# Two-layer trunk: gated recurrence, sparse attention and squared-ReLU MLPs

A Trainium2 kernel in Tile, and a series of changes to it. Each change is traced through the code, then its result is given.

The kernel keeps the residual stream in `xt` as eight chunks of [128, 256] and does its projections in F32R, with each fp32 operand split into a high and a low part by subtraction. Weight pieces stream in consumption order through five `raw_t` slots on the sync queue and are split into seven `hi_t`/`lo_t` slots. The recurrent layer and both MLPs are written in program order. The attention layer is registered as tasks in a `Plan`, whose `r` and `w` keys give each task its dependencies in registration order, and the tasks are then emitted one at a time, each after the tasks it depends on. Attention runs 16 heads through score, exponent, transpose and value stages over single-slot PSUM banks, and `pv` sums the value products of two heads, each in its own half of bank 7.

## The inputs

The reference program's inputs, by name, type and shape:

~~~text
x: float32 [1, 256, 1024]
norm_mix: float32 [2, 1024]
norm_ffn: float32 [2, 1024]
norm_final: float32 [1024]
rg_w_in: float32 [1, 1024, 2048]
rg_conv_w: float32 [1, 4, 1024]
rg_conv_b: float32 [1, 1024]
rg_w_a: float32 [1, 4, 256, 256]
rg_b_a: float32 [1, 1024]
rg_w_x: float32 [1, 4, 256, 256]
rg_b_x: float32 [1, 1024]
rg_lambda: float32 [1, 1024]
rg_w_out: float32 [1, 1024, 1024]
nsa_w_in: float32 [1, 1024, 2608]
nsa_b_gate: float32 [1, 48]
nsa_pe_k: float32 [1, 32, 64]
nsa_pe_v: float32 [1, 32, 64]
nsa_w1_k: float32 [1, 2048, 64]
nsa_w2_k: float32 [1, 64, 64]
nsa_w1_v: float32 [1, 2048, 64]
nsa_w2_v: float32 [1, 64, 64]
nsa_w_out: float32 [1, 1024, 1024]
mlp_w_up: float32 [2, 1024, 4096]
mlp_w_down: float32 [2, 4096, 1024]
~~~

## The kernel

This version passes the check below. Parts that the changes do not touch are left out, as marked.

~~~python
from contextlib import ExitStack
import numpy as np
import concourse.bass as bass
import concourse.tile as tile
from concourse import mybir
from concourse._compat import with_exitstack
F32 = mybir.dt.float32
F32R = mybir.dt.float32r
AF = mybir.ActivationFunctionType
OP = mybir.AluOpType
AX = mybir.AxisListType
PSUM = bass.MemoryType.PSUM
P = 128
S = 256
D = 1024
KC = D // P
NF = 32
NH = 16
NEG = -1e30
EPS = 1e-6
NVCOL = 560
NB = 15
NCP = 16
NRAW, NSPL = 5, 7
NPT, NTH = 3, 4
TSTAGE, FPS = 4.6, 3.2
CST = (1.0, 4.5, 9.0, 12.5)
SLACK = 0.12
V_GM, V_GF, V_GL = 0, 16, 32
V_CW, V_CB, V_BA, V_BX, V_LAM = 40, 72, 80, 88, 96
V_PEK, V_PEV, V_BG = 104, 120, 136
V_N = 184
C_ID, C_D0, C_D1, C_DC, C_MC, C_BM, C_QS, C_SL = 0, 128, 256, 512, 544, 576, 584, 592
C_N = 608
# ... lines 35 to 50 left out
def mlp_pieces(i):
    return [("up%d" % i, m) for m in range(NF)] + [("dn%d" % i, m * 4 + j) for m in range(8) for j in range(4)]
def piece_cols(name):
    return 2 * NVCOL if name == "v" else 1024
class Plan:
    def __init__(self, engines):
        self.engines, self.tasks, self.writer, self.readers = engines, [], {}, {}
    def add(self, eng, dur, fn=None, r=(), w=(), t=0.0, lag=0.15):
        if fn is None:
            eng, fn = eng, dur
        if isinstance(eng, str):
            eng = [(eng, dur, 0.0)]
        i, deps = len(self.tasks), set()
        for k in r:
            if k in self.writer:
                deps.add(self.writer[k])
            self.readers.setdefault(k, []).append(i)
        for k in w:
            deps.update(self.readers.pop(k, ()))
            if k in self.writer:
                deps.add(self.writer[k])
            self.writer[k] = i
        deps.discard(i)
        self.tasks.append((eng, fn, deps, t, lag))
    def emit(self):
# ... lines 76 to 85 left out
        while queue:
# ... lines 87 to 101 left out
            for u in users[i]:
                left[u] -= 1
                if not left[u]:
                    queue.append(u)
                    ready[u] = max(done[x][0] + (0.0 if e2 == "pe" == done[x][1] else self.tasks[x][4])
                                   for x in self.tasks[u][2] for e2 in (self.tasks[u][0][0][0],))
@with_exitstack
def trunk_kernel(ctx: ExitStack, tc: tile.TileContext, x_in, vec_in, const_in, w2_in, wts, out):
    nc = tc.nc
    ctx.enter_context(tc.manual_schedule())
    pe, dve, act, pool = nc.tensor, nc.vector, nc.scalar, nc.gpsimd
    consts = ctx.enter_context(tc.tile_pool(name="consts", bufs=1))
    xpool = ctx.enter_context(tc.tile_pool(name="xres", bufs=1))
    hpool = ctx.enter_context(tc.tile_pool(name="hsplit", bufs=1))
    wpool = ctx.enter_context(tc.tile_pool(name="weights", bufs=1))
    spool = ctx.enter_context(tc.tile_pool(name="stats", bufs=1))
    psum = ctx.enter_context(tc.tile_pool(name="psum", bufs=1, space=PSUM))
    def bank(i):
        return psum.tile([P, 512], F32, name="bank%d" % i, tag="bank%d" % i)
    def rotation(*ids):
        while True:
            for i in ids:
                yield bank(i)
    zrot = rotation(0, 1, 2, 3, 4, 5)
    zbank = lambda: next(zrot)[:, :S]
    order = weight_pieces()
    offs = np.concatenate([[0], np.cumsum([P * piece_cols(n) for n, _ in order])]).tolist()
    state = {"dma": 0, "split": 0, "lo": 0, "get": 0}
    WMAX = 2 * NVCOL
    LOOK = 6
    raw_t = [wpool.tile([P, WMAX], F32, name="raw%d" % i) for i in range(NRAW)]
    hi_t = [wpool.tile([P, WMAX], F32R, name="whi%d" % i) for i in range(NSPL)]
    lo_t = [wpool.tile([P, WMAX], F32R, name="wlo%d" % i) for i in range(NSPL)]
    def load(i, parts=1):
        n = piece_cols(order[i][0])
        src = wts[offs[i]:offs[i + 1]].rearrange("(p n) -> p n", p=P)
        for a in range(0, n, n // parts):
            nc.sync.dma_start(raw_t[i % NRAW][:, a:a + n // parts], src[:, a:a + n // parts])
    def issue(parts=1):
        if state["dma"] < len(order):
            load(state["dma"], parts)
            state["dma"] += 1
    def split_hi(eng=None):
        i = state["split"]
        if i >= len(order):
            return
        while state["dma"] <= min(i + 4, len(order) - 1):
            issue()
        n = piece_cols(order[i][0])
        (act.copy if eng is None else eng.tensor_copy)(hi_t[i % NSPL][:, :n], raw_t[i % NRAW][:, :n])
        state["split"] += 1
    def split_lo(eng=None):
        i = state["lo"]
        if i >= state["split"]:
            return
        n = piece_cols(order[i][0])
        hi, lo = hi_t[i % NSPL], lo_t[i % NSPL]
        (eng or dve).tensor_tensor(lo[:, :n], raw_t[i % NRAW][:, :n], hi[:, :n].bitcast(F32), op=OP.subtract)
        state["lo"] += 1
    deferred = []
    def later(fn):
        deferred.append(fn)
    def flush():
        todo, deferred[:] = deferred[:], []
        for fn in todo:
            fn()
    def tick(lo=None, hi=None, n=1):
        for i in range(max(n, 1)):
            more = n and state["split"] - state["get"] < LOOK
            if more:
                split_lo(lo)
# ... lines 173 to 176 left out
    def get(name, idx):
        i = state["get"]
        assert order[i] == (name, idx), (order[i], name, idx)
        state["get"] += 1
        assert state["lo"] > i
        return hi_t[i % NSPL], lo_t[i % NSPL]
    def mm3(ps, wh, wl, xh, xl, start, stop):
        pe.matmul(ps, wh, xh, start=start, stop=False)
        pe.matmul(ps, wh, xl, start=False, stop=False)
        pe.matmul(ps, wl, xh, start=False, stop=stop)
    epst = consts.tile([P, 1], F32, name="epst")
    dve.memset(epst, EPS)
    vec = consts.tile([P, V_N], F32, name="vec")
    xt = xpool.tile([P, KC, S], F32, name="xt")
    cst = consts.tile([P, C_N], F32, name="cst")
# ... lines 192 to 202 left out
    w2raw = consts.tile([64, 192], F32, name="w2raw")
    ones = consts.tile([P, 1], F32, name="ones")
    pool.memset(ones, 1.0)
    hh = hpool.tile([P, KC, S], F32R, name="hh")
    hl = hpool.tile([P, KC, S], F32R, name="hl")
    acc = spool.tile([P, S], F32, name="acc")
    rs = spool.tile([P, S], F32, name="rstd")
    rcol = spool.tile([P, 2], F32, name="rcol")
    dummy = spool.tile([P, 1], F32, name="dummy")
    sqs = [spool.tile([P, S], F32, name="sq%d" % i) for i in range(2)]
    def chunk_stats(m, eng="pool"):
# ... lines 214 to 221 left out
        if m:
            pool.tensor_tensor(acc, acc, dst, op=OP.add)
    def chunk_h(m, gcol, defer=False):
        g = vec[:, gcol + m:gcol + m + 1]
        act.activation(hh[:, m], xt[:, m], AF.Identity, scale=g)
        def lo():
            dve.scalar_tensor_tensor(hl[:, m], xt[:, m], g, hh[:, m].bitcast(F32), op0=OP.mult, op1=OP.subtract)
# ... lines 229 to 232 left out
    def stats_a(ps, srcs=None):
        srcs = srcs or (acc, sqs[1])
        for i in range(2):
            for j, t in enumerate(srcs):
                pe.matmul(ps[:, i:i + 1], t[:, i * P:(i + 1) * P], ones, start=(j == 0), stop=(j == len(srcs) - 1))
        act.activation(rcol, ps[:, 0:2], AF.Sqrt, bias=epst, scale=1.0 / D)
        dve.reciprocal(rcol, rcol)
    def stats_b(ps, copy=True):
        for i in range(2):
            pe.matmul(ps[:, i * P:(i + 1) * P], rcol[:, i:i + 1].to_broadcast([P, P]), ident, start=True, stop=True)
        if copy:
            act.copy(rs, ps[:, :S])
    def preload(func):
        act.activation(dummy, epst, func)
    def proj(z, name, idx, mid=None, at=3):
        wh, wl = get(name, idx)
        for k in range(KC):
            if mid and k == at:
                mid()
            w = slice(k * P, (k + 1) * P)
            mm3(z, wh[:, w], wl[:, w], hh[:, k], hl[:, k], k == 0, k == KC - 1)
    def residual(z, m):
        dve.tensor_tensor(xt[:, m], xt[:, m], z, op=OP.add)
    def split_first():
        hi, lo, r = hi_t[0], lo_t[0], raw_t[0]
        for a in (0, 512):
            w = slice(a, a + 512)
            dve.tensor_copy(hi[:, w], r[:, w])
            dve.tensor_tensor(lo[:, w], r[:, w], hi[:, w].bitcast(F32), op=OP.subtract)
            yield
        state["split"] = state["lo"] = 1
    with tc.tile_pool(name="x2", bufs=1) as x2p:
        x2 = x2p.tile([P, KC, S], F32, name="x2")
# ... lines 266 to 284 left out
    with ExitStack() as ph:
        rg = ph.enter_context(tc.tile_pool(name="rg", bufs=1))
        tmp = ph.enter_context(tc.tile_pool(name="rgtmp", bufs=2))
        lam = vec[:, V_LAM:V_LAM + 8]
        sp = rg.tile([P, 8], F32, name="sp")
        nsp = rg.tile([P, 8], F32, name="nsp")
        e8 = rg.tile([P, 8], F32, name="e8")
        s8 = rg.tile([P, 8], F32, name="s8")
        s2 = rg.tile([P, 8], F32, name="s2")
        ac = rg.tile([P, 8], F32, name="ac")
        NT = 9
# ... lines 296 to 298 left out
        hb = rg.tile([P, 16], F32, name="hb")
        pool.tensor_scalar(hb, vec[:, V_BA:V_BA + 16], 0.5, None, op0=OP.mult)
        def softplus_a():
            act.activation(e8, e8, AF.Exp, scale=-1.0)
            dve.tensor_scalar(s8, e8, 2.0, None, op0=OP.add)
            dve.reciprocal(s8, s8)
# ... lines 305 to 317 left out
        def rtile(d, key, name, bufs=8, dt=F32):
            d[key] = rg.tile([P, S], dt, name=name, tag=name, bufs=bufs)
            return d[key]
        def xb_mm(m, mid=None, at=3):
            z = zbank()
            proj(z, "in", 8 + m, mid, at)
            return z
        cw = lambda i, m: vec[:, V_CW + i * 8 + m:V_CW + i * 8 + m + 1]
        xps = {}
        def tap(m, i):
            dve.scalar_tensor_tensor(xb[m], xps[m][:, i:i + S], cw(i, m), xb[m], op0=OP.mult, op1=OP.add)
        def xb_step(m, z):
# ... lines 330 to 337 left out
            if m < 8:
                xps[m] = xp = tmp.tile([P, S + 3], F32, name="xp", tag="xp", bufs=3)
# ... lines 340 to 369 left out
        def lru_a(ms):
            a2 = {}
            for m in ms:
                a2[m] = tmp.tile([P, S], F32, name="a2", tag="a2", bufs=4)
                pool.tensor_tensor(a2[m], a_t[m], a_t[m], op=OP.mult)
            for m in ms:
                dve.scalar_tensor_tensor(t_t[m], a2[m], 1.0, t_t[m], op0=OP.add, op1=OP.mult)
        def lru_scan(ms):
            for m in ms:
                act.activation(t_t[m], t_t[m], AF.Sqrt, scale=0.25)
            for m in ms:
                dve.tensor_tensor(i_t[m], i_t[m], t_t[m], op=OP.mult)
            for m in ms:
                dve.tensor_tensor_scan(t_t[m], a_t[m], i_t[m], 0.0, op0=OP.mult, op1=OP.add)
        def y_chunk(m, eng=None, n=1):
            z = zbank()
            proj(z, "in", m)
            dve.tensor_tensor(rtile(y_t, m, "y"), z, rs, op=OP.mult)
            tick(eng, n=n)
# ... lines 389 to 450 left out
    def mlp(layer, epilogue):
        with ExitStack() as ph:
            up = ph.enter_context(tc.tile_pool(name="up%d" % layer, bufs=1))
            tmp = ph.enter_context(tc.tile_pool(name="mtmp%d" % layer, bufs=2))
            uh = [up.tile([P, S], F32R, name="uh", tag="uh", bufs=NF) for _ in range(NF)]
            ul = [up.tile([P, S], F32R, name="ul", tag="ul", bufs=NF) for _ in range(NF)]
            st = bank(6)
            def up_post(m, z):
                t = tmp.tile([P, S], F32, name="t", tag="t")
                dve.scalar_tensor_tensor(t, z, 0.0, rs, op0=OP.max, op1=OP.mult)
                u = tmp.tile([P, S], F32, name="u", tag="u")
                act.activation(u, t, AF.Square)
                act.activation(uh[m], t, AF.Square)
                later(lambda: dve.tensor_tensor(ul[m], u, uh[m].bitcast(F32), op=OP.subtract))
# ... lines 465 to 488 left out
    def to_mix(m):
        chunk_h(m, V_GM + 8, m < KC - 1)
        chunk_stats(m)
    mlp(0, to_mix)
    with ExitStack() as ph:
        at = ph.enter_context(tc.tile_pool(name="at", bufs=1))
        flush()
        plan = Plan({"pe": pe, "dve": dve, "act": act, "pool": pool, "sp": nc.sync})
        add = plan.add
        own_ = lambda hf: slice(hf * 64, hf * 64 + 64)
        many = lambda shape, dt, name, n: [at.tile(shape, dt, name="%s%d" % (name, i)) for i in range(n)]
        diff = lambda o, a, h: (lambda e: e.tensor_tensor(o, a, h.bitcast(F32), op=OP.subtract))
        copy = lambda o, a: (lambda e: e.copy(o, a))
        kh = at.tile([P, 4, 2 * S + NCP], F32R, name="kh")
        kl = at.tile([P, 4, 2 * S + NCP], F32R, name="kl")
        vhl = at.tile([P, 2, 2, 4, 2, 64], F32R, name="vhl")
        gts = at.tile([P, 2, NH, 3], F32, name="gts")
        gcm = at.tile([P, 4, 4, 2], F32, name="gcm")
        bhl = at.tile([P, 4, 4, 2, 64], F32R, name="bhl")
        osumt = at.tile([P, 2, S], F32, name="osum")
        osum = [osumt[:, i] for i in range(2)]
        identf = cst[:, C_ID:C_ID + P]
        idr = at.tile([P, P], F32R, name="idr")
        dmr = at.tile([P, P + S], F32R, name="dmr")
        NQ = 4
        sa, sb = many([P, S], F32R, "sa", NQ), many([P, S], F32R, "sb", NQ)
        oht, olt = (at.tile([P, 8 * S], F32R, name=n) for n in ("oh", "ol"))
        oh, ol = ([x[:, i * S:(i + 1) * S] for i in range(8)] for x in (oht, olt))
        ptt = at.tile([P, NPT * 6 * P], F32, name="pt")
        pts = [ptt[:, i * 6 * P:(i + 1) * 6 * P] for i in range(NPT)]
        ptht, ptlt = (at.tile([P, NTH * 3 * P], F32R, name=n) for n in ("pth", "ptl"))
        pth, ptl = ([x[:, i * 3 * P:(i + 1) * 3 * P] for i in range(NTH)] for x in (ptht, ptlt))
        tt = many([P, S], F32, "tt", 3)
        add("pool", 2.3, lambda e: e.memset(kl.bitcast(F32), 0.0), w=["kl"], t=-9)
        add("act", 0.2, copy(idr, identf), w=["idr"], t=1)
        add("act", 0.4, copy(dmr, cst[:, C_D0:C_D0 + P + S]), w=["dmr"], t=1)
        have = dict(state)
        piece_no = {n: i for i, n in enumerate(order)}
        seen = {"dma": have["dma"], "split": have["split"], "lo": have["lo"]}
        def w_dma(i, t):
            while seen["dma"] <= min(i, len(order) - 1):
                j = seen["dma"]
                seen["dma"] += 1
                add("sp", 1.5, lambda e, j=j: load(j), w=[("raw", j % NRAW)], t=t - 20 + j * 1e-3, lag=2.0)
        def w_split(i, t, lead=9.0):
            t -= lead
            w_dma(i, t)
            n = piece_cols(order[i][0])
            hi, lo, rw = hi_t[i % NSPL], lo_t[i % NSPL], raw_t[i % NRAW]
            if i >= seen["split"]:
                add([("act", 0.95, 0.0), ("dve", 1.1, 2.0)],
                    lambda e: (e.copy if e is act else e.tensor_copy)(hi[:, :n], rw[:, :n]),
                    r=[("raw", i % NRAW)], w=[("hi", i % NSPL)], t=t)
                seen["split"] = i + 1
            if i >= seen["lo"]:
                add([("pool", 2.3, 0.0), ("dve", 1.1, 2.0)], diff(lo[:, :n], rw[:, :n], hi[:, :n]),
                    r=[("raw", i % NRAW), ("hi", i % NSPL)], w=[("lo", i % NSPL)], t=t)
                seen["lo"] = i + 1
        pieces_used = []
        def weight(name, idx, t):
            i = piece_no[(name, idx)]
            if not pieces_used or pieces_used[-1] != i:
                assert i == have["get"] + len(pieces_used), (name, idx)
                pieces_used.append(i)
                w_split(i, t)
            return hi_t[i % NSPL], lo_t[i % NSPL], [("hi", i % NSPL), ("lo", i % NSPL)]
        zs = {}
        def zview(key, b, view):
            def get_():
                if key not in zs:
                    zs[key] = view(bank(b))
                return zs[key]
            return get_
        zcols = lambda tl: tl[:, :S]
        hkey = [("hh", k) for k in range(KC)]
        def proj_t(name, idx, b, t, step):
            wh, wl, wk = weight(name, idx, t)
            z = zview((name, idx), b, zcols)
            for i in range(4):
                def run(e, i=i):
                    for k in (2 * i, 2 * i + 1):
                        w = slice(k * P, (k + 1) * P)
                        mm3(z(), wh[:, w], wl[:, w], hh[:, k], hl[:, k], k == 0, k == KC - 1)
                add("pe", 0.655, run, r=wk + hkey[2 * i:2 * i + 2], w=[("ps", b)], t=t + i * step)
            return z, ("ps", b)
        def stats_t(t):
            st = zview("stats", 6, lambda x: x)
            def cols_(e):
                for i in range(2):
                    for j, s_ in enumerate((acc, sqs[1])):
                        e.matmul(st()[:, i:i + 1], s_[:, i * P:(i + 1) * P], ones, start=(j == 0), stop=(j == 1))
            def rows_(e):
                for i in range(2):
                    e.matmul(st()[:, i * P:(i + 1) * P], rcol[:, i:i + 1].to_broadcast([P, P]), ident,
                             start=True, stop=True)
            b6 = [("ps", 6)]
            add("pe", 0.3, cols_, r=["acc"], w=b6, t=t)
            add("act", 0.2, lambda e: e.activation(rcol, st()[:, 0:2], AF.Sqrt, bias=epst, scale=1.0 / D),
                r=b6 + ["tab"], w=["rcol"], t=t)
            add("dve", 0.1, lambda e: e.reciprocal(rcol, rcol), w=["rcol"], t=t)
            add("pe", 0.45, rows_, r=["rcol"], w=b6, t=t)
            add("act", 0.3, lambda e: e.copy(rs, st()[:, :S]), r=b6, w=["rs"], t=t)
        def table(func, t):
            add("act", 1.4, lambda e: e.activation(dummy, epst, func), w=["tab"], t=t)
        ACT_T = ["tab"]
# ... lines 594 to 621 left out
        def kkeys(g, br):
            return [("k", g, br), ("k", g, br, 1), ("k", g, br, 2)]
        pre = ph.enter_context(tc.tile_pool(name="ct", bufs=1))
        ZW = 62
# ... lines 626 to 632 left out
        w2h = pre.tile([64, 192], F32R, name="w2h")
        w2l = pre.tile([64, 192], F32R, name="w2l")
        cb = [pre.tile([64, 2], F32, name="cb%d" % i) for i in range(2)]
        hid = [pre.tile([64, 4, NCP], F32, name="hid%d" % i) for i in range(2)]
        hkh = pre.tile([64, 4 * NCP], F32R, name="hkh")
        hkl = pre.tile([64, 4 * NCP], F32R, name="hkl")
# ... lines 639 to 642 left out
        for i in range(2):
# ... lines 644 to 647 left out
            add("pool", 0.15, lambda e, i=i: e.memset(hid[i], 0.0), w=[("hid", i)], t=-5)
        def cproj(i, gp, b, t, step):
            z, zk = proj_t(("ck", "cv")[i], gp, b, t, step)
            t += 4 * step
            for hf in range(2):
                g = gp * 2 + hf
                own = own_(hf)
                dst = zfs[i][:, g * NB:(g + 1) * NB].rearrange("p n l -> p (n l)")
                for j in range(2):
                    add("dve", 0.34, lambda e, dst=dst, own=own, j=j: e.tensor_tensor(
                        dst[own_(j)], z()[own, j * 16:j * 16 + 240], rs[own, j * 16:j * 16 + 240], op=OP.mult),
                        r=[zk, "rs"], w=[("zf", i, g, j)], t=t + 0.1 * j)
        def csplit(i, t):
            keys = [("zf", i, g, j) for g in range(4) for j in range(2)] + [("zf", i, "p"), ("zf", i, "z")]
            add("act", 0.95, copy(zhs[i], zfs[i]), r=keys + zpt[i], w=[("zh", i)] + zok[i], t=t)
            add("dve", 1.1, diff(zls[i], zfs[i], zhs[i]), r=keys + zpt[i] + [("zh", i)], w=[("zl", i)] + zok[i], t=t)
        def hidden(i, b, t):
            wh, wl, wk = weight("w1k" if i == 0 else "w1v", 0, t)
            hp = zview(("hp", i), b, lambda x: x[:64])
            for q_ in range(4):
                def run(e, q_=q_):
                    for l in range(4 * q_, 4 * q_ + 4):
                        w = slice(l * 64, (l + 1) * 64)
                        mm3(hp()[:, :ZW], wh[:, w], wl[:, w], zhs[i][:, :, l], zls[i][:, :, l], l == 0, l == 15)
# ... lines 672 to 691 left out
        def vc_out(t):
# ... lines 693 to 698 left out
            o = zview("vco", 7, lambda x: x[:, :4 * 64].rearrange("p (a e) -> p a e", a=4))
            def run(e):
                for a in range(4):
                    lh, ll = (x[:, a].rearrange("p b f n -> p (b f n)") for x in (hvh, hvl))
                    mm3(o()[:, a], lh, ll, w2h[:, P:], w2l[:, P:], True, True)
# ... lines 704 to 711 left out
        def values(t):
# ... lines 713 to 715 left out
            for i in range(4):
                wh, wl, wk = weight("v", i, t + 2.8 * i)
                for kk in range(2):
                    k = 2 * i + kk
                    for h in range(2):
                        def run(e, wh=wh, wl=wl, k=k, kk=kk, h=h):
                            ts_ = slice(h * P, (h + 1) * P)
                            for b, c0 in enumerate((0, S + 48)):
                                ws = slice(kk * NVCOL + c0, kk * NVCOL + c0 + ncol[b])
                                ps = vz[h][b]()
                                e.matmul(ps, hh[:, k, ts_], wh[:, ws], start=(k == 0), stop=False)
                                e.matmul(ps, hh[:, k, ts_], wl[:, ws], start=False, stop=False)
                                e.matmul(ps, hl[:, k, ts_], wh[:, ws], start=False, stop=(k == KC - 1))
                        add("pe", 0.7, run, r=wk + [hkey[k]], w=[("ps", banks[h][0]), ("ps", banks[h][1])],
                            t=t + 2.8 * i + 1.4 * kk + 0.7 * h)
            t += 11.2
# ... lines 732 to 736 left out
            for h in range(2):
                for b in range(2):
                    rc = rcol[:, h:h + 1]
                    vk = ("vh", h, b)
                    add("act", 0.3, lambda e, h=h, b=b, rc=rc: e.activation(
                        vhl[:, h, b, :, 0], vz[h][b]()[:, :S].rearrange("p (g e) -> p g e", g=4), AF.Identity, scale=rc),
                        r=[("ps", banks[h][b]), "rcol"], w=[vk], t=t + 0.5)
                    add("dve", 0.34, lambda e, h=h, b=b, rc=rc: e.scalar_tensor_tensor(
                        vhl[:, h, b, :, 1], vz[h][b]()[:, :S].rearrange("p (g e) -> p g e", g=4), rc,
                        vhl[:, h, b, :, 0].bitcast(F32), op0=OP.mult, op1=OP.subtract),
                        r=[("ps", banks[h][b]), "rcol", vk], w=[("vl", h, b)], t=t + 1)
        def gate_t(t):
            gflat = gts.rearrange("p h a b -> p (h a b)")
            add("act", 0.2, lambda e: e.activation(gflat, gflat, AF.Tanh, scale=0.5), r=["tab"],
                w=[("gt", 0), ("gt", 1)], t=t)
            add("dve", 0.12, lambda e: e.tensor_scalar(gflat, gflat, 0.5, 0.5, op0=OP.mult, op1=OP.add),
                w=[("gt", 0), ("gt", 1)], t=t)
            for g in range(4):
                add("pool", 0.15, lambda e, g=g: e.tensor_copy(
                    gcm.rearrange("p b (c f) q -> p (b c) f q", f=2)[:, g // 2 * 4:g // 2 * 4 + 4, g % 2],
                    gts[:, :, g * 4:g * 4 + 4, 0].rearrange("p q c -> p c q")), r=[("gt", 0), ("gt", 1)],
                    w=[("gcm", g)], t=t + 1)
        mxs, sms = many([P, 4], F32, "mx", 4), many([P, 4], F32, "sm", 4)
        css, cs2, cmx = many([P, 4, 2, NCP], F32, "cs", 2), many([P, 2, 4, NCP], F32, "cq", 2), many([P, 8], F32, "cm", 2)
        pcs = many([P, S], F32R, "pc", 2)
        heads = [(p, c, hf) for p in range(2) for c in range(4) for hf in range(2)]
        sbank = [2, 3, 4]
        sn = {"n": 0}
        def compressed(a, t, dt):
            b7 = [("ps", 7)]
            sc = zview(("sc", a), 7, lambda x: x[:, :P].rearrange("p (j q n) -> p j q n", j=4, q=2))
            s, mx, sq_, pc = css[a % 2], cmx[a % 2], cs2[a % 2], pcs[a % 2]
            sk, mk, qk, pk = ("cs", a % 2), ("cm", a % 2), ("cq", a % 2), ("pc", a % 2)
            def run(e):
                for j in range(4):
                    cc, hf = 2 * a + j // 2, j % 2
                    x = (sb if hf else sa)[cc % NQ]
                    g = a // 2 * 2 + hf
                    for qc in range(2):
                        xq = x[:, qc * P:(qc + 1) * P]
                        e.matmul(sc()[:, j, qc], xq, kh[:, g, 2 * S:], start=True, stop=False)
                        e.matmul(sc()[:, j, qc], xq, kl[:, g, 2 * S:], start=False, stop=True)
            xk = [(n, (2 * a + j) % NQ) for n in ("sa", "sb") for j in range(2)]
            add("pe", 0.45, run, r=xk + ["kch", ("kcl", 0), ("kcl", 1)], w=b7, t=t)
            dc = cst[:, None, C_DC:C_DC + 32].to_broadcast([P, 4, 32])
            mc = cst[:, None, C_MC:C_MC + 32].to_broadcast([P, 4, 32])
            sl = cst[:, C_SL + 4 * a:C_SL + 4 * a + 4, None].to_broadcast([P, 4, 32])
            f3 = s.rearrange("p j q n -> p j (q n)")
            f2 = s.rearrange("p j q n -> p (j q) n")
            steps = [
                (0.2, lambda e: e.tensor_tensor(f3, sc().rearrange("p j q n -> p j (q n)"), dc, op=OP.add), b7, [sk]),
                (0.2, lambda e: e.tensor_reduce(mx, f2, axis=AX.X, op=OP.max), [sk], [mk]),
                (0.2, lambda e: e.tensor_tensor(f2, f2, mx[:, :, None].to_broadcast([P, 8, NCP]), op=OP.subtract),
                 [mk], [sk]),
                (0.2, lambda e: e.tensor_tensor(f3, f3, sl, op=OP.mult), [], [sk]),
                ("act", lambda e: e.activation(f3, f3, AF.Exp), ["tab"], [sk]),
                (0.2, lambda e: e.tensor_tensor(f3, f3, mc, op=OP.mult), [], [sk]),
                (0.2, lambda e: e.tensor_reduce(mx, f2, axis=AX.X, op=OP.add), [sk], [mk]),
                (0.07, lambda e: e.tensor_scalar(mx, mx, 1e-30, None, op0=OP.max), [], [mk]),
                (0.12, lambda e: e.reciprocal(mx, mx), [], [mk]),
                (0.08, lambda e: e.tensor_tensor(mx, mx, gcm[:, a].rearrange("p j q -> p (j q)"), op=OP.mult),
                 [("gcm", g) for g in range(4)], [mk]),
                (0.2, lambda e: e.tensor_tensor(
                    sq_, s.rearrange("p j q n -> p q j n"),
                    mx.rearrange("p (j q) -> p q j", q=2)[:, :, :, None].to_broadcast([P, 2, 4, NCP]), op=OP.mult),
                 [sk, mk], [qk]),
            ]
            for i, (d, fn, r, w) in enumerate(steps):
                if d == "act":
                    add("act", 0.2, fn, r=r, w=w, t=t + dt * i)
                else:
                    add("dve", d, fn, r=r, w=w, t=t + dt * i)
            t += dt * len(steps)
            ct_ = zview(("ct", a), 7, lambda x: x[:64, :S])
            def tr(e):
                for qc in range(2):
                    e.transpose(ct_()[:, qc * P:(qc + 1) * P], sq_[:, qc].rearrange("p j n -> p (j n)"), identf)
            add("pe", 0.22, tr, r=[qk], w=b7, t=t)
            add("act", 0.26, lambda e: e.copy(pc[:64], ct_()), r=b7, w=[pk], t=t)
            add("dve", 0.34, lambda e: e.tensor_tensor(pc[64:], ct_(), pc[:64].bitcast(F32), op=OP.subtract),
                r=b7, w=[pk], t=t)
        def scores(s, t):
# ... lines 819 to 824 left out
            for qc in range(2):
# ... lines 826 to 830 left out
                sp_ = zview(("s", s, qc), b, lambda x, nk=nk: x[:, :2 * nk].rearrange("p (b k) -> p b k", b=2))
                def run(e, sp_=sp_, qc=qc, nk=nk):
                    qs = slice(qc * P, (qc + 1) * P)
                    krow = lambda y: y[:, g, :2 * S].rearrange("p (b k) -> p b k", b=2)[:, :, :nk]
                    dm = dmr[:, qc * P:qc * P + nk]
                    e.matmul(sp_(), x[:, qs], krow(kh), start=True, stop=False)
                    e.matmul(sp_(), x[:, qs], krow(kl), start=False, stop=False)
                    e.matmul(sp_(), idr, dm[:, None, :].to_broadcast([P, 2, nk]), start=False, stop=True)
                add("pe", (0.33, 0.65)[qc], run, r=[xk, "idr", "dmr", "kl"] + kkeys(g, 0) + kkeys(g, 1), w=bk, t=t)
                mq = mx[:, 2 * qc:2 * qc + 2]
                mk = ("mx", s % 4, qc)
                add("dve", (0.33, 0.6)[qc], lambda e, mq=mq, sp_=sp_: e.tensor_reduce(mq, sp_(), axis=AX.X, op=OP.max),
                    r=bk, w=[mk], t=t + 0.3)
                add("dve", 0.07, lambda e, mq=mq: e.tensor_scalar(mq, mq, -slope, None, op0=OP.mult), w=[mk], t=t + 0.4)
                def ex(e, sp_=sp_, qc=qc, nk=nk):
                    for b in range(2):
                        o = qc * 2 * P + b * nk
                        j = 2 * qc + b
                        e.activation(pt[:, o:o + nk], sp_()[:, b], AF.Exp, bias=mx[:, j:j + 1], scale=slope,
                                     accum_out=sm[:, j:j + 1])
                add("act", (0.68, 0.9)[qc], ex, r=bk + [mk, "tab"], w=[("pt", s % NPT, qc), ("sm", s % 4, qc)], t=t + 0.6)
        def rescale(s, t):
            p, c, hf = heads[s]
            h = (2 * p + hf) * 4 + c
            sm, pt = sms[s % 4], pts[s % NPT]
# ... lines 856 to 865 left out
                    lambda e, v=v, qc=qc, nk=nk: e.tensor_tensor(
                        v, v, sm[:, 2 * qc:2 * qc + 2, None].to_broadcast([P, 2, nk]), op=OP.mult),
                    r=[("sm", s % 4, qc)], w=[("pt", s % NPT, qc)], t=t + 0.2)
        def transposes(s, t):
            pt = pts[s % NPT]
            for b in range(2):
                bk = [("ps", 5 + b)]
                tp = zview(("tp", s, b), 5 + b, lambda x: x[:, :3 * P])
                def run(e, tp=tp, b=b):
                    for i, o in enumerate((b * P, 2 * P + b * S, 2 * P + b * S + P)):
                        e.transpose(tp()[:, i * P:(i + 1) * P], pt[:, o:o + P], identf)
                add("pe", 0.33, run, r=[("pt", s % NPT, 0), ("pt", s % NPT, 1)], w=bk, t=t)
                i = (2 * s + b) % NTH
                add("act", 0.37, lambda e, tp=tp, i=i: e.copy(pth[i], tp()), r=bk, w=[("pth", i)], t=t + 0.3)
                add("dve", 0.47, lambda e, tp=tp, i=i: e.tensor_tensor(ptl[i], tp(), pth[i].bitcast(F32),
                                                                       op=OP.subtract),
                    r=bk + [("pth", i)], w=[("ptl", i)], t=t + 0.4)
        def pv(pr, t):
            p = pr // 4
            a = pr // 2
            bk = [("ps", 7)]
            o = zview(("o", pr), 7, lambda x: x.rearrange("p (f s) -> p f s", f=2))
            x = osum[pr % 2]
            for hf in range(2):
                g = 2 * p + hf
                def run_c(e, hf=hf):
                    e.matmul(o()[:, hf], bhl[:, a, pr % 2 * 2 + hf].rearrange("p i e -> p (i e)"), pcs[a % 2], start=True,
                             stop=False)
                add("pe", 0.11, run_c, r=[("bdh", a), ("bdl", a), ("pc", a % 2)], w=bk, t=t)
                for b in range(2):
                    i = (2 * (2 * pr + hf) + b) % NTH
                    def run(e, b=b, g=g, hf=hf, i=i):
                        for kt in range(2):
                            w = vhl[:, kt, b, g].rearrange("p i e -> p (i e)")
                            for y in (pth[i], ptl[i]):
                                if kt:
                                    e.matmul(o()[:, hf, P:], w, y[:, S:], start=False, stop=b == 1 and y is ptl[i])
                                else:
                                    e.matmul(o()[:, hf], w, y[:, :S], start=False, stop=False)
                    add("pe", 0.33, run, r=[("pth", i), ("ptl", i)] + [(n, h, b) for n in ("vh", "vl") for h in range(2)],
                        w=bk, t=t + 0.1 + 0.35 * (2 * hf + b))
            for hf in range(2):
                add("act", 0.26, lambda e, hf=hf: e.copy(x[own_(hf)], o()[own_(1 - hf), hf]), r=bk,
                    w=[("osum", pr % 2, hf)] + ([("bd", pr)] if pr < 2 else []),
                    t=t + 1.5)
                add("dve", 0.34, lambda e, hf=hf: e.tensor_tensor(x[own_(hf)], x[own_(hf)], o()[own_(hf), hf], op=OP.add),
                    r=bk, w=[("osum", pr % 2, hf)], t=t + 1.6)
            add("act", 0.31, copy(oh[pr], x), r=[("osum", pr % 2, 0), ("osum", pr % 2, 1)], w=[("oh", pr)], t=t + 2)
            add([("pool", 0.57, 0.0), ("dve", 0.34, 1.0)], diff(ol[pr], x, oh[pr]), r=[("osum", pr % 2, 0), ("osum", pr % 2, 1), ("oh", pr)],
                w=[("ol", pr)], t=t + 2.3)
        def out_t(half, m, b, t, step):
            wh, wl, wk = weight("o%d" % half, m // 2, t)
            z = zview(("out", half, m), b, zcols)
            for ks in ((0, 1), (2, 3)) if half == 0 else ((0, 1), (2,), (3,)):
                def run(e, ks=ks):
                    for kk in ks:
                        o = (m % 2) * 512 + kk * P
                        k = half * 4 + kk
                        mm3(z(), wh[:, o:o + P], wl[:, o:o + P], oh[k], ol[k], kk == 0, kk == 3)
                add("pe", 0.33 * len(ks), run, r=wk + [(n, half * 4 + kk) for n in ("oh", "ol") for kk in ks],
                    w=[("ps", b)], t=t)
                t += step * len(ks) / 2
            add("dve", 0.34, lambda e: residual(z(), m), r=[("ps", b)], w=[("xt", m)], t=t)
            return t
        def norm_t(m, t):
            g = vec[:, V_GF + 8 + m:V_GF + 9 + m]
            add("act", 0.35, lambda e: e.activation(hh[:, m], xt[:, m], AF.Identity, scale=g), r=[("xt", m)],
                w=[("hh", m)], t=t)
            add("dve", 0.4, lambda e: e.scalar_tensor_tensor(hl[:, m], xt[:, m], g, hh[:, m].bitcast(F32), op0=OP.mult,
                                                             op1=OP.subtract), r=[("xt", m)], w=[("hh", m)], t=t)
            dst, dk = (acc, "acc") if m == 0 else (sqs[m % 2], ("sq", m % 2))
            if m == KC - 1:
                add("dve", 0.34, lambda e: e.tensor_tensor(dst, xt[:, m], xt[:, m], op=OP.mult), r=[("xt", m)], w=[dk],
                    t=t)
                return
            add([("act", 0.35, 0.0), ("pool", 0.57, 0.0)],
                lambda e: e.activation(dst, xt[:, m], AF.Square) if e is act else
                e.tensor_tensor(dst, xt[:, m], xt[:, m], op=OP.mult), r=[("xt", m)], w=[dk], t=t + 0.3)
            if m:
                add("pool", 0.57, lambda e: e.tensor_tensor(acc, acc, dst, op=OP.add), r=[dk], w=["acc"], t=t + 0.6)
        PJ = 0.66
        stats_t(1.4)
        cproj(0, 0, 0, 0.0, PJ)
        cproj(0, 1, 1, 2.7, PJ)
        csplit(0, 6)
        table(AF.Gelu_apprx_tanh, 4)
        cproj(1, 0, 2, 5.4, PJ)
        cproj(1, 1, 3, 8.0, PJ)
        csplit(1, 11)
        kchunk(0, 0, 0, 10.7, PJ)
        kchunk(0, 1, 1, 13.3, PJ)
        hidden(0, 4, 16)
        kc_out(19)
        hidden(1, 5, 19)
        vc_out(22)
        table(AF.Exp, 24)
        values(22.5)
        gate_t(34)
        qchunk(0, 6, 34, PJ)
        T0, T = 37.0, TSTAGE
        frot = 0
        fillers = [("q", c) for c in (1, 2, 3)] + [("ks", 1), ("kw", 1)] + [("q", c) for c in (4, 5, 6, 7)]
        step = T / FPS
        events = []
        for i, (nm, c) in enumerate(fillers):
            t = T0 + 4 * i * step
            b = i % 2
            events.append((t, 0, (lambda nm=nm, c=c, b=b, t=t: qchunk(c, b, t, step) if nm == "q" else
                                  kchunk(1, ("ks", "kw").index(nm), b, t, step))))
        n0 = 4 * len(fillers)
        for m in range(8):
            t = T0 + (n0 + 2 * m) * step
            events.append((t, 0, lambda m=m, t=t: out_t(0, m, (len(fillers) + m) % 2, t, step)))
        for s in range(16):
            events.append((T0 + s * T, 1, lambda s=s: scores(s, T0 + s * T)))
            events.append((T0 + (s + 1) * T - 1.5, 1, lambda s=s: rescale(s, T0 + (s + 1) * T - 1.5)))
            events.append((T0 + (s + 1.6) * T, 1, lambda s=s: transposes(s, T0 + (s + 1.6) * T)))
        for pr in range(8):
            events.append((T0 + (2 * pr + 3.4) * T, 1, lambda pr=pr: pv(pr, T0 + (2 * pr + 3.4) * T)))
        for a, s in enumerate(CST):
            events.append((T0 + s * T, 1, lambda a=a, s=s: compressed(a, T0 + s * T, 0.15 * T)))
        for _, _, fn in sorted(events, key=lambda x: x[:2]):
# ... lines 988 to 999 left out
    fin = ctx.enter_context(tc.tile_pool(name="fin", bufs=1))
    xg = fin.tile([P, KC, S], F32, name="xg")
    def to_final(m):
        chunk_stats(m)
        act.activation(xg[:, m], xt[:, m], AF.Identity, scale=vec[:, V_GL + m:V_GL + m + 1])
    mlp(1, to_final)
    st, sb2 = bank(6), bank(7)
    stats_a(st)
    stats_b(sb2, copy=False)
    def final(eng, q, a, n, src):
        eng.tensor_tensor(xg[:, a:a + n], xg[:, a:a + n], src[:, None, :].to_broadcast([P, n, S]), op=OP.mult)
        q.dma_start(out[:, a:a + n], xg[:, a:a + n])
    final(dve, nc.sync, 0, 2, sb2[:, :S])
    act.copy(rs, sb2[:, :S])
    final(pool, nc.scalar, 6, 1, rs)
    final(dve, nc.scalar, 2, 2, rs)
    final(dve, nc.sync, 4, 2, rs)
    final(dve, nc.scalar, 7, 1, rs)
def _chunk(w, m):
    return w[:, m * P:(m + 1) * P].reshape(-1, P, P).transpose(1, 0, 2).reshape(P, -1)
def _arrange(inp):
    f = {k: np.asarray(v) for k, v in inp.items()}
# ... lines 1022 to 1033 left out
    ], axis=1)
    w2 = np.concatenate([f["nsa_w2_k"][0], f["nsa_w2_k"][0], f["nsa_w2_v"][0]], axis=1)
    win = f["nsa_w_in"][0]
    perm = []
    for p in range(2):
        for c in range(4):
            for hf in range(2):
                h = (2 * p + hf) * 4 + c
                perm += list(range(h * 64, (h + 1) * 64))
    wq = win[:, perm]
    kv = lambda i: win[:, D + i * S:D + (i + 1) * S]
    wv = np.concatenate([kv(3), win[:, D + 6 * S:], kv(5)], axis=1).reshape(KC, P, NVCOL)
    wo = f["nsa_w_out"][0][perm]
    w1 = {"w1k": f["nsa_w1_k"][0], "w1v": f["nsa_w1_v"][0]}
    def piece(name, i):
        if name == "in":
            return _chunk(f["rg_w_in"][0], i)
        if name == "gate":
            ws = [f["rg_w_a"][0, i], f["rg_w_x"][0, i]]
            return np.concatenate([_chunk(w, m) for w in ws for m in range(2)], axis=1)
        if name == "out":
            return _chunk(f["rg_w_out"][0], i)
        if name[:2] == "up":
            return _chunk(f["mlp_w_up"][int(name[2])], i)
        if name[:2] == "dn":
            w = f["mlp_w_down"][int(name[2])]
            return _chunk(w[(i % 4) * D:(i % 4 + 1) * D], i // 4)
        if name in ("ck", "cv", "ks", "kw"):
            return _chunk(kv({"ck": 0, "cv": 1, "ks": 2, "kw": 4}[name]), i)
        if name == "v":
            return wv[2 * i:2 * i + 2].transpose(1, 0, 2).reshape(P, -1)
        if name in w1:
            w = w1[name].reshape(2, 16, 64, 64)
            return w.transpose(0, 2, 1, 3).reshape(P, -1)
        if name == "q":
            return _chunk(wq, i)
        half = int(name[1])
        w = wo[half * 512:(half + 1) * 512]
        return np.concatenate([_chunk(w, 2 * i), _chunk(w, 2 * i + 1)], axis=1)
    wts = np.concatenate([np.ascontiguousarray(piece(n, i)).reshape(-1) for n, i in weight_pieces()])
    h = np.arange(1, NH + 1, dtype=np.float64)
# ... lines 1075 to 1097 left out
def kernel(**inputs):
# ... lines 1099 to 1102 left out
    for i, a in enumerate(_arrange(inputs)):
        arrays["in_%d_dram" % i] = a
        args.append(nc.dram_tensor("in_%d_dram" % i, a.shape, mybir.dt.from_np(a.dtype), kind="ExternalInput").ap())
    args.append(nc.dram_tensor("out_0_dram", (P, KC, S), F32, kind="ExternalOutput").ap())
# ... lines 1107 to 1112 left out
~~~

## The check

Each version is built for the chip and then run in the instruction-level simulator with its race detector on. The run must end, and the outputs must be finite and agree with the reference within bounds. A version can fail by a data race (a PSUM bank conflict among them), a semaphore race, a deadlock, NaN or inf, wrong values, a read of memory that it has not written, or a refusal by the build. The simulator fills memory that was never written with NaN and refuses most reads of bytes that still belong to an earlier tile. Tile gives a tile its slot at its first write; tiles of one tag take their slots in the order in which the code first writes them, while other ready work may be reordered; a deadlock over slots is found when the kernel is built.

## Change 1, to the kernel above

This one passes the check and is taken as given; a later change starts from it.

~~~diff
--- before.py
+++ after.py
@@ -529,7 +529,7 @@
             while seen["dma"] <= min(i, len(order) - 1):
                 j = seen["dma"]
                 seen["dma"] += 1
-                add("sp", 1.5, lambda e, j=j: load(j), w=[("raw", j % NRAW)], t=t - 20 + j * 1e-3, lag=2.0)
+                add("sp", 1.5, lambda e, j=j: issue(), w=[("raw", j % NRAW)], t=t - 20 + j * 1e-3, lag=2.0)
         def w_split(i, t, lead=9.0):
             t -= lead
             w_dma(i, t)
~~~

## Change 2, to the kernel above

~~~diff
--- before.py
+++ after.py
@@ -875,35 +875,37 @@
                     for i, o in enumerate((b * P, 2 * P + b * S, 2 * P + b * S + P)):
                         e.transpose(tp()[:, i * P:(i + 1) * P], pt[:, o:o + P], identf)
                 add("pe", 0.33, run, r=[("pt", s % NPT, 0), ("pt", s % NPT, 1)], w=bk, t=t)
-                i = (2 * s + b) % NTH
+                i = s // 2 * 4 % NTH + 2 * b + s % 2
                 add("act", 0.37, lambda e, tp=tp, i=i: e.copy(pth[i], tp()), r=bk, w=[("pth", i)], t=t + 0.3)
                 add("dve", 0.47, lambda e, tp=tp, i=i: e.tensor_tensor(ptl[i], tp(), pth[i].bitcast(F32),
                                                                        op=OP.subtract),
                     r=bk + [("pth", i)], w=[("ptl", i)], t=t + 0.4)
         def pv(pr, t):
-            p = pr // 4
-            a = pr // 2
+            p, a, n0 = pr // 4, pr // 2, pr * 4 % NTH
             bk = [("ps", 7)]
             o = zview(("o", pr), 7, lambda x: x.rearrange("p (f s) -> p f s", f=2))
             x = osum[pr % 2]
-            for hf in range(2):
-                g = 2 * p + hf
-                def run_c(e, hf=hf):
-                    e.matmul(o()[:, hf], bhl[:, a, pr % 2 * 2 + hf].rearrange("p i e -> p (i e)"), pcs[a % 2], start=True,
+            f = pr % 2
+            g = 2 * p + f
+            ks = [[("pth", i), ("ptl", i), ("pth", i + 1), ("ptl", i + 1)] for i in (n0, n0 + 2)]
+            def run_c(e):
+                for i in range(2):
+                    e.matmul(o()[:, i], bhl[:, a, i * 2 + f].rearrange("p i e -> p (i e)"), pcs[a % 2], start=i == 0,
                              stop=False)
-                add("pe", 0.11, run_c, r=[("bdh", a), ("bdl", a), ("pc", a % 2)], w=bk, t=t)
-                for b in range(2):
-                    i = (2 * (2 * pr + hf) + b) % NTH
-                    def run(e, b=b, g=g, hf=hf, i=i):
-                        for kt in range(2):
-                            w = vhl[:, kt, b, g].rearrange("p i e -> p (i e)")
-                            for y in (pth[i], ptl[i]):
-                                if kt:
-                                    e.matmul(o()[:, hf, P:], w, y[:, S:], start=False, stop=b == 1 and y is ptl[i])
-                                else:
-                                    e.matmul(o()[:, hf], w, y[:, :S], start=False, stop=False)
-                    add("pe", 0.33, run, r=[("pth", i), ("ptl", i)] + [(n, h, b) for n in ("vh", "vl") for h in range(2)],
-                        w=bk, t=t + 0.1 + 0.35 * (2 * hf + b))
+            add("pe", 0.22, run_c, r=[("bdh", a), ("bdl", a), ("pc", a % 2)], w=bk, t=t)
+            for b in range(2):
+                def run(e, b=b):
+                    n = n0 + 2 * b
+                    for kt in range(2):
+                        w = vhl[:, kt, b, g].rearrange("p i e -> p (i e)")
+                        for j, y in enumerate((ptht, ptlt)):
+                            y = y[:, n * 3 * P:(n + 2) * 3 * P].rearrange("p (i q) -> p i q", i=2)
+                            if kt:
+                                e.matmul(o()[:, :, P:], w, y[:, :, S:], start=False, stop=b == 1 and j == 1)
+                            else:
+                                e.matmul(o(), w, y[:, :, :S], start=False, stop=False)
+                add("pe", 0.655, run, r=ks[b] + [(n, h, b) for n in ("vh", "vl") for h in range(2)], w=bk,
+                    t=t + 0.2 + 0.7 * b)
             for hf in range(2):
                 add("act", 0.26, lambda e, hf=hf: e.copy(x[own_(hf)], o()[own_(1 - hf), hf]), r=bk,
                     w=[("osum", pr % 2, hf)] + ([("bd", pr)] if pr < 2 else []),
@@ -1043,7 +1045,10 @@
     wq = win[:, perm]
     kv = lambda i: win[:, D + i * S:D + (i + 1) * S]
     wv = np.concatenate([kv(3), win[:, D + 6 * S:], kv(5)], axis=1).reshape(KC, P, NVCOL)
-    wo = f["nsa_w_out"][0][perm]
+    wo = f["nsa_w_out"][0]
+    perm_o = [h * 64 + e for p in range(2) for cp in range(2) for g in (2 * p, 2 * p + 1)
+              for h in (g * 4 + 2 * cp, g * 4 + 2 * cp + 1) for e in range(64)]
+    wo = wo[perm_o]
     w1 = {"w1k": f["nsa_w1_k"][0], "w1v": f["nsa_w1_v"][0]}
     def piece(name, i):
         if name == "in":
~~~

`pv` now multiplies two heads per matmul with one `vhl` group `g = 2 * p + f`, over regrouped `pth`/`ptl` slots, and the output weight rows follow `perm_o`. Two things are to be checked: whether `heads[2 * pr]` and `heads[2 * pr + 1]` both belong to the group `g` that `pv(pr)` uses, and whether `perm_o` lists heads in the order in which `oh` holds them.

`heads` keeps the order `(p, c, hf) for p in range(2) for c in range(4) for hf in range(2)`. So `heads[2 * pr]` is (p, c, 0) and `heads[2 * pr + 1]` is (p, c, 1), with c = pr % 4, and their groups are 2p and 2p + 1. The new `pv` sets `f = pr % 2` and `g = 2 * p + f` and multiplies slots n and n + 1, one per head, by the single `vhl[:, kt, b, g]`. For pr = 0 that is group 0. Head (0, 0, 1) belongs to group 1, so its probabilities meet the values of group 0. Every `pr` has one such half.

`rescale` numbers heads by `h = (2 * p + hf) * 4 + c`, so `oh[0]` comes from heads 0 and 4 and `oh[1]` from heads 1 and 5. `perm_o` lists 0, 1 and then 4, 5, so the output rows disagree as well. The index `i * 2 + f` adds head 1's compressed part to the half that carries head 4's probabilities. The value product mixes groups before `perm_o` is applied, and the output is finite but wrong.

Verdict: it gives wrong values.

Result: the version gave wrong values.

~~~text
output 0 (1, 256, 1024): relative error 1.243e-01 (under 2e-2 is asked for); farthest at (0, 27, 108): 2.133211851119995 for 18.59078598022461
~~~

## Change 3, on top of change 1

~~~diff
--- before.py
+++ after.py
@@ -132,15 +132,16 @@
     raw_t = [wpool.tile([P, WMAX], F32, name="raw%d" % i) for i in range(NRAW)]
     hi_t = [wpool.tile([P, WMAX], F32R, name="whi%d" % i) for i in range(NSPL)]
     lo_t = [wpool.tile([P, WMAX], F32R, name="wlo%d" % i) for i in range(NSPL)]
-    def load(i, parts=1):
+    def issue(parts=1):
+        i = state["dma"]
+        if i >= len(order):
+            return
         n = piece_cols(order[i][0])
+        t = raw_t[i % NRAW]
         src = wts[offs[i]:offs[i + 1]].rearrange("(p n) -> p n", p=P)
         for a in range(0, n, n // parts):
-            nc.sync.dma_start(raw_t[i % NRAW][:, a:a + n // parts], src[:, a:a + n // parts])
-    def issue(parts=1):
-        if state["dma"] < len(order):
-            load(state["dma"], parts)
-            state["dma"] += 1
+            nc.sync.dma_start(t[:, a:a + n // parts], src[:, a:a + n // parts])
+        state["dma"] += 1
     def split_hi(eng=None):
         i = state["split"]
         if i >= len(order):
@@ -944,8 +945,8 @@
             if m:
                 add("pool", 0.57, lambda e: e.tensor_tensor(acc, acc, dst, op=OP.add), r=[dk], w=["acc"], t=t + 0.6)
         PJ = 0.66
+        cproj(0, 0, 0, 0.0, PJ)
         stats_t(1.4)
-        cproj(0, 0, 0, 0.0, PJ)
         cproj(0, 1, 1, 2.7, PJ)
         csplit(0, 6)
         table(AF.Gelu_apprx_tanh, 4)
~~~

`load` is folded into `issue`, and the first `cproj` call is registered in the plan before `stats_t` instead of after it. Two things are to be checked: whether the `dve` tasks of `cproj(0, 0, ...)` read the `rs` that `stats_t` writes, and whether each `issue()` fills the `raw_t` slot of its piece and advances `state["dma"]` once.

`cproj` registers four `dve` tasks, two values of `hf` times two of `j`, with `r=[zk, "rs"]`. `Plan.add` takes a read dependency only from `self.writer`, which holds earlier registrations. The task `e.copy(rs, st()[:, :S])` with `w=["rs"]` belongs to `stats_t`, which is now registered afterwards, so the four tasks take no edge from it. They enter `self.readers["rs"]` instead, and the copy then picks them up through `deps.update(self.readers.pop(k, ()))`. A task is queued only when `left[u]` reaches zero, so the copy is emitted behind all four, whatever the times 0.0 and 1.4 say.

The four tasks therefore multiply by the `rs` that `up_post` of `mlp(0, to_mix)` was using, the scale of the previous norm. Groups 0 and 1 of `zfs[0]` carry it, while `cproj(0, 1, 1, 2.7, PJ)` scales groups 2 and 3 with the new one.

The folded `issue` reads `i = state["dma"]`, fills `raw_t[i % NRAW]` and adds one after its loop, so that place holds. The compressed keys of two groups are built from a stale norm, and the attention output is wrong.

Verdict: it gives wrong values.

Result: the version gave wrong values.

~~~text
output 0 (1, 256, 1024): relative error 3.388e-02 (under 2e-2 is asked for); farthest at (0, 75, 264): 17.277238845825195 for 24.258060455322266
~~~

## Change 4, to the kernel above

~~~diff
--- before.py
+++ after.py
@@ -905,10 +905,10 @@
                     add("pe", 0.33, run, r=[("pth", i), ("ptl", i)] + [(n, h, b) for n in ("vh", "vl") for h in range(2)],
                         w=bk, t=t + 0.1 + 0.35 * (2 * hf + b))
             for hf in range(2):
-                add("act", 0.26, lambda e, hf=hf: e.copy(x[own_(hf)], o()[own_(1 - hf), hf]), r=bk,
+                add("act", 0.26, lambda e, hf=hf: e.copy(x[own_(hf)], o()[64:, hf]), r=bk,
                     w=[("osum", pr % 2, hf)] + ([("bd", pr)] if pr < 2 else []),
                     t=t + 1.5)
-                add("dve", 0.34, lambda e, hf=hf: e.tensor_tensor(x[own_(hf)], x[own_(hf)], o()[own_(hf), hf], op=OP.add),
+                add("dve", 0.34, lambda e, hf=hf: e.tensor_tensor(x[own_(hf)], x[own_(hf)], o()[:64, hf], op=OP.add),
                     r=bk, w=[("osum", pr % 2, hf)], t=t + 1.6)
             add("act", 0.31, copy(oh[pr], x), r=[("osum", pr % 2, 0), ("osum", pr % 2, 1)], w=[("oh", pr)], t=t + 2)
             add([("pool", 0.57, 0.0), ("dve", 0.34, 1.0)], diff(ol[pr], x, oh[pr]), r=[("osum", pr % 2, 0), ("osum", pr % 2, 1), ("oh", pr)],
~~~

For both values of `hf`, `pv` now copies `o()[64:, hf]` into `osum` and adds `o()[:64, hf]`, where the halves previously swapped with `hf`. Two things are to be checked: whether the add at `hf=1` may take `x[64:]` from SBUF and `o()[:64, 1]` from PSUM at different start partitions, and whether each `osum` half receives both partition halves exactly once.

At `hf=1` the add takes `x[own_(hf)]`, SBUF partitions 64 to 127, and `o()[:64, hf]`, PSUM partitions 0 to 63, and writes back to `x[own_(hf)]`. The Trainium skill, page "VectorE: DVE Perf Modes", ties both the hang and the refused start partitions to two SBUF inputs in different quadrants. This instruction has one SBUF input and one PSUM input, so neither applies. At `hf=0` both inputs start at partition 0.

The stationary operand is `vhl[:, kt, b, g]` flattened by `"p i e -> p (i e)"`, so `o()[:64, hf]` holds the products with the high part of the values and `o()[64:, hf]` those with the low part. For each `hf` the copy takes the upper half and the add takes the lower, once each. At `hf=1` the two addends only change places.

Copy and add both write `("osum", pr % 2, hf)`, so the add depends on the copy. Both read `("ps", 7)`, whose last writer is the final matmul task of this `pv`. Each `osum` half gets its complete sum.

Verdict: it passes the check.

Result: the version passed the check.
